# A change to a kernel

A Trainium2 kernel in Tile. Each change is traced through the code before it is run; then its result is given, and at the end why.

## The inputs

From the reference program:

~~~python
D_MODEL = 1024
BATCH = 1
SEQ = 256
DEPTH = 2
D_MLSTM = D_MODEL
N_MLSTM_HEADS = 4
MLSTM_HEAD_DIM = D_MLSTM // N_MLSTM_HEADS
D_CONV = D_MODEL
N_CONV_GROUPS = 8
D_MIX = D_MLSTM + D_CONV
D_IN_PROJ = 2 * D_MLSTM + 2 * D_CONV
MLSTM_CONV_K = 4
CONFORMER_CONV_K = 31
CHUNK = 128
D_FF = 4 * D_MODEL
N_ADA = 6
EPS = 1e-6
DEPTH_2 = 1
MEM_LEN = 256
RMS_EPS = 1e-6
NEG_INF = -1e30
FORCE = 1e6
POOL_WINDOWS = (2, 4, 8, 16)
POOL_GROUPS = len(POOL_WINDOWS)
POOL_GROUP_DIM = D_MODEL // 8
POOL_WIDTH = POOL_GROUPS * POOL_GROUP_DIM
NSA_HEADS = 16
NSA_KV_HEADS = 4
NSA_GROUP = NSA_HEADS // NSA_KV_HEADS
HEAD_DIM = 64
NSA_WIDTH = NSA_HEADS * HEAD_DIM
KV_WIDTH = NSA_KV_HEADS * HEAD_DIM
CMP_LEN = 32
CMP_STRIDE = 16
SEL_BLOCK = 64
N_SELECT = 16
WINDOW = 512
NSA_Q_BLOCK = 64
X_HEADS = 4
X_HEAD_DIM = 128
X_WIDTH = X_HEADS * X_HEAD_DIM
N_BUCKETS = 32
MAX_DISTANCE = 128
PEER_HEADS = 8
N_KEYS = 128
N_EXPERTS = N_KEYS * N_KEYS
PEER_QDIM = 256
PEER_HALF = PEER_QDIM // 2
def setup_inputs(seed=0):
    out = dict(first_inputs(seed))
    for name, value in second_inputs(seed + 1).items():
        if name != "x":
            out[name + "_2"] = value
    return out
def setup_inputs(seed=0):
    import zlib
    import numpy as np
    out = dict(_drawn_inputs(seed))
    spreads = {}
    factors = {'b_conv_m': 5.224,
     'g_mh': 3.716,
     'b_dw': 3.966,
     'g_cn': 2.967,
     'b_cn': 8.0,
     'pe_k_2': 64.0,
     'g_mem_2': 8.0,
     'g_ffn_2': 5.874,
     'rel_bias_2': 3.061,
     'pool_scale_2': 3.895}
    for name, (base, spread) in spreads.items():
        noise = np.random.default_rng([zlib.crc32(name.encode()), seed]).standard_normal(out[name].shape)
        drawn = base * np.exp(spread * noise) if base else spread * noise
        out[name] = __import__('jax').numpy.asarray(drawn.astype(out[name].dtype))
    for name, factor in factors.items():
        out[name] = (out[name] * factor).astype(out[name].dtype)
    return out
~~~

## The kernel

This version passes the check below. Parts that the changes do not touch are left out, as marked.

~~~python
import math
from contextlib import ExitStack
import concourse.bass as bass
import concourse.tile as tile
from concourse import mybir
from concourse._compat import with_exitstack
F32 = mybir.dt.float32
F32R = mybir.dt.float32r
U32 = mybir.dt.uint32
AF = mybir.ActivationFunctionType
OP = mybir.AluOpType
PSUM = bass.MemoryType.PSUM
P = 128
T = 256
D = 1024
KC = 8
L1 = 2
N_B = 101
STORE = 72
EPS = 1e-6
COLS = {}
NCOL = 0
for _l in range(L1):
    for _n, _w in (("b_ada", 48), ("g_pre_mix", 8), ("g_post_mix", 8), ("g_pre_mlp", 8), ("g_post_mlp", 8),
                   ("b_conv_m", 8), ("g_mh", 8), ("b_dw", 8), ("g_cn", 8), ("b_cn", 8),
                   ("w_conv_m", 32), ("w_dw", 256), ("b_gi", 1), ("b_gf", 1)):
        COLS[_n, _l] = (NCOL, _w)
        NCOL += _w
for _n, _w in (("c", 8), ("g_mix_2", 8), ("pool_scale_2", 4), ("g_mem_2", 8), ("g_ffn_2", 8), ("g_final_2", 8)):
    COLS[_n] = (NCOL, _w)
    NCOL += _w
CONST = {}
NCONST = 0
for _n, _w in (("ident", 128), ("sel_i", 128), ("sel_f", 128), ("sel_b", 512), ("diag", 32), ("has", 1), ("rcnt", 64)):
    CONST[_n] = (NCONST, _w)
    NCONST += _w
class Stream:
    RAW, HI, LO = 4, 4, 3
    def __init__(self, nc, pool):
        self.nc, self.pool = nc, pool
        self.units = []
        self.n_dma = self.n_hi = self.n_lo = self.n_use = 0
        self.raw, self.hi, self.lo = {}, {}, {}
        self.sub = nc.vector
    def add(self, ap):
        self.units.append(ap)
    def pump(self):
        nc, n = self.nc, len(self.units)
        while True:
            moved = False
            while self.n_dma < n and self.n_dma < self.n_lo + self.RAW:
                t = self.pool.tile([P, KC, P], F32, name="wraw", tag="wraw", bufs=self.RAW)
                nc.sync.dma_start(t, self.units[self.n_dma])
                self.raw[self.n_dma] = t
                self.n_dma += 1
                moved = True
            i = self.n_hi
            if i < self.n_dma and i < self.n_use + self.HI:
                self.hi[i] = self.pool.tile([P, KC, P], F32R, name="whi", tag="whi", bufs=self.HI)
                nc.scalar.copy(self.hi[i], self.raw[i])
                self.n_hi += 1
                moved = True
            i = self.n_lo
            if i < self.n_hi and i < self.n_use + self.LO:
                self.lo[i] = self.pool.tile([P, KC, P], F32R, name="wlo", tag="wlo", bufs=self.LO)
                self.sub.tensor_tensor(out=self.lo[i], in0=self.raw.pop(i), in1=self.hi[i].bitcast(F32),
                                       op=OP.subtract)
                self.n_lo += 1
                moved = True
            if not moved:
                break
    def next(self):
        self.pump()
        i = self.n_use
        assert i < self.n_lo
        self.n_use += 1
        return self.hi.pop(i), self.lo.pop(i)
@with_exitstack
def build(ctx: ExitStack, tc: tile.TileContext, A, out, stop=None):
    nc = tc.nc
    ctx.enter_context(tc.manual_schedule())
    ADA = 3.0
    const = ctx.enter_context(tc.tile_pool(name="const", bufs=1))
    wp = ctx.enter_context(tc.tile_pool(name="wp", bufs=1))
    act = ctx.enter_context(tc.tile_pool(name="act", bufs=11))
    sm = ctx.enter_context(tc.tile_pool(name="sm", bufs=2))
    ps = ctx.enter_context(tc.tile_pool(name="ps", bufs=1, space=PSUM))
    dram = ctx.enter_context(tc.tile_pool(name="dram", bufs=1, space=bass.MemoryType.DRAM))
    b1_stack = ExitStack()
    b1 = b1_stack.enter_context(tc.tile_pool(name="b1", bufs=1))
    def big(name, shape=(P, KC, T), dt=F32):
        return act.tile(list(shape), dt, name=name, tag="act")
    def small(name, n=T, bufs=2):
        return sm.tile([P, n], F32, name=name, tag=name, bufs=bufs)
    def mm_bank():
        return ps.tile([P, 512], F32, name="mm", tag="mm", bufs=2)
    def aux_bank():
        return ps.tile([P, 512], F32, name="aux", tag="aux", bufs=2)
    def acc_bank():
        return ps.tile([P, 512], F32, name="acc", tag="acc", bufs=4)
    mm = nc.tensor.matmul
    sc = nc.scalar
    ve = nc.vector
    cols = const.tile([P, NCOL], F32, name="cols")
    nc.sync.dma_start(cols, A["cols"])
    def col(name, l=None, i=0, n=1):
        o, w = COLS[(name, l)] if l is not None else COLS[name]
        return cols[:, o + i:o + i + n]
    x = const.tile([P, KC, T], F32, name="x")
    nc.sync.dma_start(x, A["xT"])
    cst = const.tile([P, NCONST], F32, name="cst")
    nc.sync.dma_start(cst, A["cst"])
    def cc(name, i=0, n=None):
        o, w = CONST[name]
        return cst[:, o + i:o + i + (n or w)]
    ident = cc("ident")
    eps = const.tile([P, 1], F32, name="eps")
    nc.gpsimd.memset(eps, EPS)
    ones = {}
    for d in (1, 128, 256):
        ones[d] = const.tile([P, P], F32, name=f"ones{d}")
        nc.gpsimd.memset(ones[d], 1.0 / d)
    table = [None]
    def tab(name):
        if table[0] != name:
            sc.preload_act_table_set(name)
            table[0] = name
    LNEXP, SILU, EXP = "natural_log_exp_and_others", "silu_and_others", "exp_and_others"
    pending = []
    def flush():
        while pending:
            pending.pop(0)()
    def split_chunk(src, hi, lo):
        sc.copy(hi, src)
        pending.append(lambda: ve.tensor_tensor(out=lo, in0=src, in1=hi.bitcast(F32), op=OP.subtract))
    later = []
    def run_later():
        while later:
            later.pop(0)()
    bgq, fillq = [], []
    credit = [0.0]
    def bg(budget):
        credit[0] += budget
        while bgq and credit[0] > 0:
            try:
                credit[0] -= next(bgq[0]) or 1.0
            except StopIteration:
                bgq.pop(0)
        if not bgq:
            credit[0] = 0.0
    def fill(n):
        while n > 0 and fillq:
            try:
                next(fillq[0])
                n -= 1
            except StopIteration:
                fillq.pop(0)
    def finish(g):
        for _ in g:
            pass
    ws = Stream(nc, wp)
    def three(o, hi, lo, rhs, start, stop):
        xh, xl = rhs
        mm(o, hi, xh, start=start, stop=False)
        mm(o, hi, xl, start=False, stop=False)
        mm(o, lo, xh, start=False, stop=stop)
    def unit(rhs, o, start, stop):
        flush()
        hi, lo = ws.next()
        for k in range(KC):
            three(o, hi[:, k, :], lo[:, k, :], rhs[k], start and k == 0, stop and k == KC - 1)
            if k == 3:
                run_later()
    def unit_pair(rhs, outs):
        flush()
        w = [ws.next() for _ in outs]
        for k in range(KC):
            for o, (hi, lo) in zip(outs, w):
                three(o, hi[:, k, :], lo[:, k, :], rhs[k], k == 0, k == KC - 1)
            if k == 3:
                run_later()
    def pairs(hi, lo):
        return [(hi[:, k, :], lo[:, k, :]) for k in range(KC)]
    def sum_acc(o, sq, k):
        mm(o[:, :T], ones[1], sq, start=k == 0, stop=k == KC - 1)
    def rstd_of(o):
        r = small("rs_r")
        tab(LNEXP)
        sc.activation(r, o[:, :T], AF.Ln, bias=eps, scale=1.0 / D)
        sc.activation(r, r, AF.Exp, scale=-0.5)
        return r
    def sumsq(src):
        o = aux_bank()
        for k in range(KC):
            q = small("sq", bufs=2)
            sc.activation(q, src[:, k, :], AF.Square)
            sum_acc(o, q, k)
        return o
# ... lines 199 to 213 left out
    def premod(l, g, isc):
        s = b1.tile([P, KC], F32, name="premod", tag="premod", bufs=2)
        ve.scalar_tensor_tensor(out=s, in0=mods[l][:, isc * 8:isc * 8 + 8], scalar=1.0, in1=col(g, l, n=8),
                                op0=OP.add, op1=OP.mult)
        return s
    def gated(l, g, igt):
        s = b1.tile([P, KC], F32, name="gated", tag="gated", bufs=2)
        ve.tensor_tensor(out=s, in0=mods[l][:, igt * 8:igt * 8 + 8], in1=col(g, l, n=8), op=OP.mult)
        return s
    def evict_y(o, y, k, gcol, so):
        q = small("sq", bufs=2)
        sc.activation(q, o, AF.Square)
        sc.activation(y[:, k, :], o, AF.Identity, scale=gcol[:, k:k + 1])
        later.append(lambda: sum_acc(so, q, k))
    def residual(y, so):
        run_later()
        r = rstd_of(so)
        fill(2)
        o = aux_bank()
        for k in range(KC):
            t = small("ta", bufs=3)
# ... lines 235 to 243 left out
    csil = const.tile([P, KC], F32, name="csil")
    sc.activation(csil, col("c", n=8), AF.Silu)
    crep = const.tile([P, KC, 32], F32, name="crep")
    ve.tensor_copy(crep, csil[:, :, None].to_broadcast([P, KC, 32]))
    mods = [const.tile([P, 48], F32, name=f"mod{l}") for l in range(L1)]
    def ada(l, part, bank, ahead, eng):
        wt = {}
        def load(n):
            if n < 4:
                wt[n] = big("wada", (P, 2, D))
                eng.dma_start(wt[n], A["w_ada"][l, 2 * n * P:2 * (n + 1) * P, part * D:(part + 1) * D].rearrange(
                    "(a p) d -> p a d", a=2))
        for n in range(ahead):
            load(n)
        yield ADA
        o = bank()
        for n in range(4):
            w = wt.pop(n)
            for a in range(2):
                for g in range(4):
                    mm(o[32 * g:32 * g + 32, 0:T], crep[:, 2 * n + a, :], w[:, a, g * T:(g + 1) * T],
                       start=n == 0 and a == 0, stop=n == 3 and a == 1, tile_position=(0, 32 * g))
            load(n + ahead)
            yield ADA
        row = b1.tile([P, 512], F32, name="wide", tag="wide", bufs=3)
        sc.copy(row[:, 0:T], o[:, 0:T])
        yield 1.0
        tr = bank()
        for b in range(2):
            nc.tensor.transpose(tr[:, b * P:(b + 1) * P], row[:, b * P:(b + 1) * P], ident)
        m = mods[l][:, part * 8:(part + 1) * 8]
        src = tr[:, 0:T].rearrange("p (b g r) -> p g b r", b=2, g=4)[:, :, :, 0]
        ve.tensor_tensor(out=m.rearrange("p (g b) -> p g b", b=2), in0=src,
                         in1=col("b_ada", l, part * 8, 8).rearrange("p (g b) -> p g b", b=2), op=OP.add)
        yield 1.0
    rvd = dram.tile([16, 384], F32, name="rvd")
    def bias_rows():
        relx = b1.tile([33, 16], F32, name="relx")
        nc.gpsimd.memset(relx[32:33, :], -1e30)
        nc.sync.dma_start(relx[0:32, :], A["rel"])
        oh = b1.tile([P, 512], F32, name="wide", tag="wide", bufs=3)[0:33, 0:384]
        nc.sync.dma_start(oh, A["buckets"])
        o = aux_bank()
        mm(o[0:16, 0:384], relx, oh, start=True, stop=True)
        rv = b1.tile([P, 512], F32, name="wide", tag="wide", bufs=3)[0:16, 0:384]
        ve.tensor_copy(rv, o[0:16, 0:384])
        nc.gpsimd.dma_start(rvd, rv)
    memo = {}
    def memory_prep():
        mt = big("mem")
        nc.gpsimd.dma_start(mt, A["memT"])
        yield
        o = aux_bank()
        for k in range(KC):
            q = small("sq", bufs=2)
# ... lines 299 to 310 left out
            split_chunk(t, hi[:, k, :], lo[:, k, :])
            if k % 2:
                yield
        memo["h"] = pairs(hi, lo)
        memo["kv"] = big("mkv", (P, 2, 4, T))
        yield
    def memory_keys():
        for c in range(4):
            o = mm_bank()
            hi, lo = ws.next()
            for k in range(KC):
                three(o[:, :T], hi[:, k, :], lo[:, k, :], memo["h"][k], k == 0, k == KC - 1)
                if k % 2:
                    yield
            sc.copy(memo["kv"][:, 0, c, :], o[:, :T])
    def memory_values():
        outs = [mm_bank(), mm_bank()]
        for _ in token_major(memo["h"], outs, 4, 512):
            yield
        for s in range(2):
            sc.copy(memo["kv"][:, 1, 2 * s:2 * s + 2, :].rearrange("p a b -> p (a b)"), outs[s])
    def token_major(rhs, outs, n_units, n):
        per = 1024 // n
        for u in range(n_units):
            hi, lo = ws.next()
            h2 = hi.rearrange("p a b -> p (a b)")
            l2 = lo.rearrange("p a b -> p (a b)")
            for s in range(2):
                for i in range(per):
                    k = u * per + i
                    xh, xl = rhs[k][0][:, s * P:(s + 1) * P], rhs[k][1][:, s * P:(s + 1) * P]
                    wh, wl = h2[:, i * n:(i + 1) * n], l2[:, i * n:(i + 1) * n]
                    o = outs[s][:, 0:n]
                    mm(o, xh, wh, start=k == 0, stop=False)
                    mm(o, xh, wl, start=False, stop=False)
                    mm(o, xl, wh, start=False, stop=k == KC - 1)
                    if n == 512 or i % 2:
                        yield
    if stop is None or stop < 2:
        for l in range(L1 if stop is None else stop + 1):
            for u in range(54):
                ws.add(A["wA"][l, u])
            if l == 1 and stop is None:
                for u in range(4):
                    ws.add(A["wB"][u])
            for u in range(54, 118):
                ws.add(A["wA"][l, u])
    if stop is None or stop >= 2:
        for u in range(4 if stop is None else 0, N_B):
            ws.add(A["wB"][u])
        for j in range(STORE):
            ws.add(A["pu"][j])
        for j in range(P):
            if j + STORE < P:
                ws.add(A["pu"][j + STORE])
            ws.add(A["pv"][:, j, :].rearrange("i (c d) -> i c d", c=KC))
    apad = [b1.tile([P, 288], F32, name=f"apad{i}") for i in range(2)]
    xpad = [b1.tile([P, 3 + T], F32, name=f"xpad{i}") for i in range(3)]
    for t in apad + xpad:
        nc.gpsimd.memset(t, 0.0)
    cvd = [dram.tile([D, 288], F32, name=f"cvd{l}") for l in range(L1)]
    def layer(l, xo):
        h = modulated(x, xo, premod(l, "g_pre_mix", 1), mods[l][:, 0:8], l == 0)
        tab(SILU)
        wg = b1.tile([P, 24, 32], F32, name="wg", tag="wg", bufs=1)
        nc.gpsimd.dma_start(wg, A["wg"][l])
        if l == 0:
            bgq.extend(ada(0, n, acc_bank, 2, nc.gpsimd) for n in (2, 3, 4))
        else:
            bgq.extend(ada(1, n, acc_bank, 2, nc.gpsimd) for n in (2, 3, 4, 5))
        win = {}
        def conv_load(c):
            if c >= KC:
                return
            r = b1.tile([P, 4, 284], F32, name="cwin", tag="cwin", bufs=2)
            src = cvd[l][:, :]
            for j in range(4):
                nc.sync.dma_start(r[32 * j:32 * j + 32],
                                    bass.AP(tensor=src.tensor, offset=src.offset + c * P * 288 + j,
                                            ap=[[288, 32], [32 * 288, 4], [1, 284]]))
            t = b1.tile([P, 32, 32], F32, name="ctap", tag="ctap", bufs=2)
            nc.gpsimd.tensor_tensor(out=t, in0=col("w_dw", l, c * 32, 32)[:, :, None].to_broadcast([P, 32, 32]),
                                    in1=cc("diag")[:, None, :].to_broadcast([P, 32, 32]), op=OP.mult)
            win[c] = (r, t)
        def conv31(c):
            o = aux_bank()
            r, t = win.pop(c)
            for k in range(8):
                for g in range(4):
                    mm(o[32 * g:32 * g + 32, 0:T], t[:, g * 8 + k, :], r[:, g, 4 * k:4 * k + T], start=k == 0,
                       stop=k == 7, tile_position=(0, 32 * g))
                if k % 2:
                    yield
            conv_load(c + 2)
            sc.activation(cv[:, c, :], o[:, 0:T], AF.Identity, bias=col("b_dw", l, c), scale=0.5)
        def conv_norm(c2):
            mu = aux_bank()
            cp2 = cv[:, 2 * c2:2 * c2 + 2, :].rearrange("p a b -> p (a b)")
            mm(mu, ones[128], cp2, start=True, stop=True)
            ve.tensor_tensor(out=cp2, in0=cp2, in1=mu, op=OP.subtract)
            sq = b1.tile([P, 512], F32, name="wide", tag="wide", bufs=3)
            sc.activation(sq, cp2, AF.Square)
            yield
            mm(mu, ones[128], sq, start=True, stop=True)
            s2 = b1.tile([P, 512], F32, name="wide", tag="wide", bufs=3)
            tab(LNEXP)
            sc.activation(s2, mu, AF.Ln, bias=eps)
            sc.activation(s2, s2, AF.Exp, scale=-0.5)
            ve.tensor_tensor(out=cp2, in0=cp2, in1=s2, op=OP.mult)
            yield
        for c in range(KC):
            ob, oa = mm_bank(), mm_bank()
            if c == 0:
                unit_pair(h, [ob[:, :T], oa[:, :T]])
            else:
                unit(h, ob[:, :T], True, True)
            sg = small("sg")
            sc.activation(sg, ob[:, :T], AF.Tanh, scale=0.5)
            bg(1)
            if c:
                unit(h, oa[:, :T], True, True)
            ap = apad[c % 2]
            ve.scalar_tensor_tensor(out=ap[:, 30:286], in0=sg, scalar=1.0, in1=oa[:, :T], op0=OP.add, op1=OP.mult)
            nc.gpsimd.dma_start(cvd[l][c * P:(c + 1) * P, :], ap)
            bg(1)
        conv_load(0)
        conv_load(1)
        xms = {}
        xmh, xml = big("xm_h", dt=F32R), big("xm_l", dt=F32R)
        xch, xcl = big("xc_h", dt=F32R), big("xc_l", dt=F32R)
        def conv4(c):
            t = small("ta", bufs=3)
            xm = xms.pop(c)
            sc.activation(t, xm[:, 0:T], AF.Identity, scale=col("w_conv_m", l, c * 4), bias=col("b_conv_m", l, c))
            for k in range(1, 4):
                ve.scalar_tensor_tensor(out=t, in0=xm[:, k:k + T], scalar=col("w_conv_m", l, c * 4 + k), in1=t,
                                        op0=OP.mult, op1=OP.add)
            xc = small("tb", bufs=3)
            sc.activation(xc, t, AF.Silu)
            split_chunk(xc, xch[:, c, :], xcl[:, c, :])
        sz = big("sz")
        hg = b1.tile([P, KC], F32, name="hg", tag="hg", bufs=2)
        ve.tensor_scalar(hg, col("g_mh", l, n=8), 0.5, None, op0=OP.mult)
        for c in range(KC):
            o = mm_bank()
            unit(h, o[:, :T], True, True)
            xm = xms[c] = xpad[c % 3]
            sc.copy(xm[:, 3:], o[:, :T])
            split_chunk(xm[:, 3:], xmh[:, c, :], xml[:, c, :])
            if c:
                conv4(c - 1)
            bg(1)
            o = mm_bank()
            unit(h, o[:, :T], True, True)
            sc.activation(sz[:, c, :], o[:, :T], AF.Tanh, scale=0.5)
            sc.activation(sz[:, c, :], sz[:, c, :], AF.Identity, scale=hg[:, c:c + 1], bias=hg[:, c:c + 1])
            bg(1)
        conv4(KC - 1)
        bg(1000)
        cv = big("cv")
        for c in range(KC):
            bgq.append(conv31(c))
            if c % 2:
                bgq.append(conv_norm(c // 2))
        flush()
        v = big("v", (P, 2, 4, 256))
        vsum = b1.tile([P, 2, 4], F32, name="vsum", tag="vsum", bufs=1)
        for hp in range(2):
            hi, lo = ws.next()
            for j in range(2):
                hd = 2 * hp + j
                for s in range(2):
                    o = mm_bank()
                    for k in range(2):
                        xh = xmh[:, hd * 2 + k, s * P:(s + 1) * P]
                        xl = xml[:, hd * 2 + k, s * P:(s + 1) * P]
                        wi = (j * 2 + k) * 2
                        wh = hi[:, wi:wi + 2, :].rearrange("p a b -> p (a b)")
                        wl = lo[:, wi:wi + 2, :].rearrange("p a b -> p (a b)")
                        mm(o[:, :T], xh, wh, start=k == 0, stop=False)
                        mm(o[:, :T], xh, wl, start=False, stop=False)
                        mm(o[:, :T], xl, wh, start=False, stop=k == 1)
                    sc.activation(v[:, s, hd, :], o[:, :T], AF.Copy, accum_out=vsum[:, s, hd:hd + 1])
        vT = big("vT")
        def transpose_v(c2):
            o = aux_bank()
            for j in range(2):
                c = 2 * c2 + j
                for s in range(2):
                    nc.tensor.transpose(o[:, j * T + s * P:j * T + (s + 1) * P],
                                        v[:, s, c // 2, (c % 2) * P:(c % 2 + 1) * P], ident)
            ve.tensor_copy(vT[:, 2 * c2:2 * c2 + 2, :].rearrange("p a b -> p (a b)"), o)
        q, kk = big("q"), big("k")
        n = 0
        for dst in (q, kk):
            for hp in range(2):
                hi, lo = ws.next()
                for j in range(2):
                    hd = 2 * hp + j
                    for m in range(2):
                        o = mm_bank()
                        for k in range(2):
                            wi = (j * 2 + k) * 2 + m
                            three(o[:, :T], hi[:, wi, :], lo[:, wi, :],
                                  (xch[:, hd * 2 + k, :], xcl[:, hd * 2 + k, :]), k == 0, k == 1)
                        sc.copy(dst[:, hd * 2 + m, :], o[:, :T])
                transpose_v(n)
                n += 1
        go = aux_bank()
        for i in (4, 5, 2, 3, 0, 1):
            for g in range(4):
                n = i * 4 + g
                src = (q, kk, vT)[n // 8][:, n % 8, :]
                mm(go[32 * g:32 * g + 32, :T], wg[:, n, :], src, start=i == 4, stop=i == 1,
                   tile_position=(0, 32 * g))
        rows = big("rows")
        gsb = rows[:, 0, :]
        ve.tensor_copy(gsb, go[:, :T])
        bg(1)
        gp = aux_bank()
        mm(gp[:, 0:T], cc("sel_f"), gsb, start=True, stop=True)
        mm(gp[:, T:], cc("sel_i"), gsb, start=True, stop=True)
        fg, ig, ft = rows[:, 1, :], rows[:, 2, :], rows[:, 3, :]
        bcum, rr, mx, emt = rows[:, 4, :], rows[:, 5, :], rows[:, 6, :], rows[:, 7, :]
        tab(LNEXP)
        sc.activation(ft, gp[:, 0:T], AF.Abs, bias=col("b_gf", l))
        sc.activation(ft, ft, AF.Exp, scale=-1.0)
        sc.activation(ft, ft, AF.Ln, bias=1.0)
        ve.tensor_scalar(fg, gp[:, 0:T], col("b_gf", l), 0.0, op0=OP.add, op1=OP.min)
        ve.tensor_scalar(ig, gp[:, T:], col("b_gi", l), None, op0=OP.add)
        ss = []
        def scores(hd):
            so = acc_bank()
            ss.append(so)
            for k in range(2):
                kc = hd * 2 + k
                mm(so[:, 0:T], kk[:, kc, 0:P], q[:, kc, :], start=k == 0, stop=k == 1)
            for k in range(2):
                kc = hd * 2 + k
                mm(so[:, T:384], kk[:, kc, P:], q[:, kc, P:], start=k == 0, stop=k == 1)
# ... lines 551 to 556 left out
        bg(2)
        rT = aux_bank()
        for s in range(2):
            nc.tensor.transpose(rT[:, s * P:(s + 1) * P], rr[:, s * P:(s + 1) * P], ident)
        ve.tensor_tensor_scan(mx, one_row, rr, 0.0, op0=OP.mult, op1=OP.max)
        negm = b1.tile([P, 512], F32, name="wide", tag="wide", bufs=3)[:, 0:384]
        ve.tensor_scalar(negm[:, 0:T], mx, -1.0, None, op0=OP.mult)
        ve.tensor_scalar(negm[:, T:], mx[:, P:], -1.0, None, op0=OP.mult)
        rc = b1.tile([P, 2, 4], F32, name="rc", tag="rc", bufs=1)
        ve.tensor_copy(rc, rT[:, 0:T].rearrange("p (s h r) -> p s h r", s=2, h=4)[:, :, :, 0])
        ve.tensor_tensor(out=emt, in0=bcum, in1=mx, op=OP.add)
        nv = b1.tile([P, 2, 4], F32, name="nv", tag="nv", bufs=1)
# ... lines 569 to 571 left out
        def weights(hd):
            wb = mm_bank()
            mm(wb[:, 0:384], cc("sel_b", hd * P, P), negm, start=True, stop=True)
            w = b1.tile([P, 384], F32, name="mw", tag="mw", bufs=2)
            tab(LNEXP)
            sc.activation(w[:, 0:T], wb[:, 0:T], AF.Exp, bias=rc[:, 0, hd:hd + 1])
            sc.activation(w[:, T:], wb[:, T:384], AF.Exp, bias=rc[:, 1, hd:hd + 1])
            for o in (0, T):
                nc.gpsimd.affine_select(w[:, o:o + P], w[:, o:o + P], pattern=[[1, P]], compare_op=OP.is_ge,
                                        fill=0.0, base=0, channel_multiplier=-1)
            wts.append(w)
        weights(0)
        sc.activation(emt, emt, AF.Exp, scale=-1.0)
        den = aux_bank()
        nsb = big("nsb")
        for hd in range(4):
            for s in range(2):
                ve.tensor_scalar(v[:, s, hd, :], v[:, s, hd, :], nv[:, s, hd:hd + 1], None, op0=OP.add)
            sw = b1.tile([P, 384], F32, name="msw", tag="msw", bufs=2)
# ... lines 591 to 594 left out
            bg(1)
            no = acc_bank()
            for e in range(2):
                mm(no[:, e * T:(e + 1) * T], v[:, 0, hd, e * P:(e + 1) * P], sw[:, 0:T], start=True, stop=False)
                mm(no[:, e * T + P:(e + 1) * T], v[:, 1, hd, e * P:(e + 1) * P], sw[:, T:], start=False, stop=True)
            mm(den[32 * hd:32 * hd + 32, 0:T], ones[1][:, 0:32], sw[:, 0:T], start=True, stop=False,
               tile_position=(0, 32 * hd))
            mm(den[32 * hd:32 * hd + 32, P:T], ones[1][:, 0:32], sw[:, T:], start=False, stop=True,
               tile_position=(0, 32 * hd))
            sq = b1.tile([P, 512], F32, name="wide", tag="wide", bufs=3)
            sc.activation(sq, no, AF.Square)
            ve.tensor_tensor(out=nsb[:, 2 * hd:2 * hd + 2, :], in0=no.rearrange("p (a b) -> p a b", a=2),
                             in1=sz[:, 2 * hd:2 * hd + 2, :], op=OP.mult)
            for e in range(2):
                mm(den[32 * hd:32 * hd + 32, T:], ones[256][:, 0:32], sq[:, e * T:(e + 1) * T], start=e == 0,
                   stop=e == 1, tile_position=(0, 32 * hd))
        dd, vv = rows[:, 0, :], rows[:, 1, :]
        sc.activation(dd, den[:, 0:T], AF.Abs)
        ve.tensor_tensor(out=dd, in0=dd, in1=emt, op=OP.max)
        ve.scalar_tensor_tensor(out=dd, in0=dd, scalar=EPS, in1=dd, op0=OP.mult, op1=OP.mult)
        ve.tensor_tensor(out=vv, in0=den[:, T:], in1=dd, op=OP.add)
        ve.tensor_scalar(vv, vv, 1e18, None, op0=OP.min)
        tab(LNEXP)
        sc.activation(vv, vv, AF.Ln)
        sc.activation(vv, vv, AF.Exp, scale=-0.5)
        bg(4)
        hmh, hml = big("hm_h", dt=F32R), big("hm_l", dt=F32R)
        for hd in range(4):
            o = acc_bank()
            mm(o[:, 0:T], cc("sel_b", hd * P, P), vv, start=True, stop=True)
            for e in range(2):
                c = hd * 2 + e
                ve.tensor_tensor(out=nsb[:, c, :], in0=nsb[:, c, :], in1=o[:, 0:T], op=OP.mult)
                flush()
                split_chunk(nsb[:, c, :], hmh[:, c, :], hml[:, c, :])
            bg(1)
        bg(10000)
        ah, al = big("a_h", dt=F32R), big("a_l", dt=F32R)
        hm = pairs(hmh, hml)
        accs = [acc_bank() for _ in range(4)]
        yo = [accs[m // 2][:, (m % 2) * T:(m % 2 + 1) * T] for m in range(KC)]
        tab(SILU)
        if l == 1 and stop is None:
            bgq.append(memory_prep())
        for m in range(KC):
            unit(hm, yo[m], m % 2 == 0, False)
            sc.activation(cv[:, m, :], cv[:, m, :], AF.Silu, bias=col("b_cn", l, m), scale=col("g_cn", l, m))
            split_chunk(cv[:, m, :], ah[:, m, :], al[:, m, :])
            bg(1)
        if l == 0:
            fillq.append(ada(0, 5, mm_bank, 4, nc.gpsimd))
            fill(1)
        elif stop is None:
            fillq.append(memory_keys())
        gc = gated(l, "g_post_mix", 2)
        y = big("y")
        so = aux_bank()
        for m in range(KC):
            unit(pairs(ah, al), yo[m], False, m % 2 == 1)
            bg(1)
            if m % 2:
                evict_y(yo[m - 1], y, m - 1, gc, so)
                evict_y(yo[m], y, m, gc, so)
        bg(1000)
        xo = residual(y, so)
        h = modulated(x, xo, premod(l, "g_pre_mlp", 4), mods[l][:, 24:32])
        fill(1000)
        accs = [acc_bank() for _ in range(4)]
        yo = [accs[m // 2][:, (m % 2) * T:(m % 2 + 1) * T] for m in range(KC)]
        gc = gated(l, "g_post_mlp", 5)
        so = None
        if l == 0 and stop is None:
            bgq.append(ada(1, 0, aux_bank, 2, nc.gpsimd))
        def square(c, o, fh, fl):
            r = small("ta", bufs=3)
            sc.activation(r, o, AF.Relu)
            f = small("tb", bufs=3)
            sc.activation(f, r, AF.Square)
            split_chunk(f, fh[:, c, :], fl[:, c, :])
        for kg in range(4):
            fh, fl = big("f_h", dt=F32R), big("f_l", dt=F32R)
            for c in range(KC):
                if kg == 0 and c < 2:
                    if c == 0:
                        o2 = [mm_bank()[:, :T] for _ in range(2)]
                        unit_pair(h, o2)
                    square(c, o2[c], fh, fl)
                    continue
                o = mm_bank()
                unit(h, o[:, :T], True, True)
                square(c, o[:, :T], fh, fl)
                bg(1)
            if kg == 3:
                y = big("y")
                so = aux_bank()
                if l == 0:
                    fillq.append(ada(1, 1, mm_bank, 4, nc.gpsimd))
                    fill(1)
                elif stop is None:
                    fillq.append(memory_values())
            for m in range(KC):
                unit(pairs(fh, fl), yo[m], kg == 0 and m % 2 == 0, kg == 3 and m % 2 == 1)
                if kg == 3 and m % 2:
                    evict_y(yo[m - 1], y, m - 1, gc, so)
                    evict_y(yo[m], y, m, gc, so)
        return residual(y, so)
    bias_rows()
    if stop is None or stop < 2:
        parts = [ada(0, n, mm_bank, 4, nc.sync) for n in (1, 0)]
        for g in parts:
            next(g)
        xo = sumsq(x)
        for g in parts:
            finish(g)
        for l in range(L1):
            xo = layer(l, xo)
            fill(1000)
            if stop == l:
                break
    else:
        xo = sumsq(x)
    b1_stack.close()
    if stop is not None and stop < 2:
        nc.sync.dma_start(out, x)
        return
    if stop is not None:
        finish(memory_prep())
        flush()
        finish(memory_keys())
        finish(memory_values())
    wk_stack = ctx.enter_context(ExitStack())
    wk = wk_stack.enter_context(tc.tile_pool(name="wk", bufs=1))
    wcmp = big("wcmp", (P, 2, 16, 64))
    nc.sync.dma_start(wcmp, A["wcmp"])
    pe = wk.tile([P, 2, 16], F32, name="pe")
    nc.sync.dma_start(pe, A["pe"])
    wgrp = wk.tile([P, 4, P], F32, name="wgrp")
    nc.sync.dma_start(wgrp, A["wgrp"])
    src = rvd[:, :]
    tzs = []
    for g2 in range(2):
        tz = big("tz", (P, KC, T))
        nc.sync.dma_start(tz, bass.AP(tensor=src.tensor, offset=src.offset + g2 * 8 * 384,
                                      ap=[[1, P], [384, 8], [1, T]]))
        tzs.append(tz)
    kcz = wk.tile([P, 4, 32], F32, name="kcz")
    nc.gpsimd.memset(kcz, 0.0)
    vcx = wk.tile([P, 2, 4, 32], F32, name="vcx")
    nc.gpsimd.memset(vcx, 0.0)
    vcr = wk.tile([P, 4, 4, 64], F32, name="vcr")
    nc.gpsimd.memset(vcr, 0.0)
    tcm = wk.tile([P, 2, 16, 32], F32, name="tcm")
    nc.gpsimd.memset(tcm, -1e30)
    up = wk.tile([P, 16 + T], F32, name="up")
    nc.gpsimd.memset(up[:, 0:16], 0.0)
    mkv = memo["kv"]
    h = modulated(x, xo, col("g_mix_2", n=8), None)
    tab(EXP)
    kz = big("kz", (P, 4, 512))
    nc.gpsimd.memset(kz, 0.0)
    def tokens(i, outs):
        tok = wk.tile([P, 4, T], F32, name="tok", tag="st", bufs=2)
        for c in range(2):
            for hf in range(2):
                r = slice(64 * hf, 64 * hf + 64)
                sc.copy(tok[0:64, 2 * c + hf, :], outs[c][r, :T])
                ve.tensor_copy(tok[64:128, 2 * c + hf, 0:T - 1], outs[c][r, 1:T])
        blk = wk.tile([P, 16, 4, 15], F32, name="blk", tag="pt", bufs=2)
        for l2 in range(0, 16, 8):
            ve.tensor_tensor(out=blk[:, l2:l2 + 8],
# ... lines 765 to 767 left out
    def compress(i, blk):
        o = aux_bank()
        for l in range(16):
            for hf in range(2):
# ... lines 772 to 780 left out
    def spread_vc():
        tr = aux_bank()
        for gp in range(2):
            nc.tensor.transpose(tr[:, gp * P:(gp + 1) * P], vcx[:, gp].rearrange("p a b -> p (a b)"), ident)
        for r in range(4):
            b = slice(32 * r, 32 * r + 32)
            ve.tensor_copy(vcr[b, r].rearrange("p a b -> p (a b)"), tr[b, 0:T])
# ... lines 788 to 795 left out
    bgs = wk.tile([P, 2, 3, 16], F32, name="bgs")
# ... lines 797 to 800 left out
    def spread_gates():
        tr = aux_bank()
        for t in range(2):
            nc.tensor.transpose(tr[:, t * P:(t + 1) * P], bgT[:, t * P:(t + 1) * P], ident)
        ve.tensor_scalar(bgs.rearrange("p t b h -> p t (b h)"),
                         tr[:, 0:T].rearrange("p (t n) -> p t n", t=2)[:, :, 0:48], 1.0, 0.5, op0=OP.add,
                         op1=OP.mult)
        ve.tensor_scalar(bgs[:, 0, 0, :], bgs[:, 0, 0, :], cc("has"), None, op0=OP.mult)
# ... lines 809 to 822 left out
    pct = wk.tile([P, 4, T], F32, name="pct")
    def cmp_steps(g):
        gp = g // 2
        o = aux_bank()
        for r in range(4):
            mm(o[32 * r:32 * r + 32, 0:T], kcz[:, g, :], q[:, gp * 4 + r, :], start=True, stop=True,
# ... lines 829 to 831 left out
        yield
        tr = aux_bank()
        for t in range(2):
            nc.tensor.transpose(tr[:, t * P:(t + 1) * P], s[:, t * P:(t + 1) * P], ident)
        p = wk.tile([P, 2, 4, 32], F32, name="pc", tag="pc", bufs=2)
# ... lines 837 to 839 left out
        m = wk.tile([P, 2, 4], F32, name="cm", tag="cm", bufs=2)
# ... lines 841 to 849 left out
        yield
        tr = aux_bank()
        for t in range(2):
            nc.tensor.transpose(tr[:, t * P:(t + 1) * P], p[:, t].rearrange("p r c -> p (r c)"), ident)
        sc.copy(pct[:, g, :], tr[:, 0:T])
        yield
    def cmp_all():
        gens = [cmp_steps(g) for g in range(4)]
        for n in range(7):
            for g in range(3, -1, -1):
                if 0 <= n - g < 4:
                    next(gens[g])
            yield
    bgq.append(cmp_all())
    for c in range(4):
        o = mm_bank()
# ... lines 866 to 878 left out
    def cross():
# ... lines 880 to 883 left out
        def c1(t, h2):
            if h2 == 0:
                ps_[t] = (wk.tile([P, 4, T], F32, name="xp", tag="st", bufs=2),
                          wk.tile([P, 4], F32, name="xm4", tag="xm4", bufs=2),
                          wk.tile([P, 4], F32, name="xf4", tag="xf4", bufs=2))
            p, m, f = ps_[t]
            o = acc_bank()
            for j in range(2):
                hd = 2 * h2 + j
# ... lines 893 to 900 left out
        def c2(t):
            p, m, f = ps_[t]
            ve.reciprocal(f, f)
            for hd in range(4):
                ve.tensor_scalar(p[:, hd, :], p[:, hd, :], f[:, hd:hd + 1], None, op0=OP.mult)
        def c3(t, h2):
            p = ps_[t][0]
            tr = aux_bank()
            for j in range(2):
                for mb in range(2):
                    nc.tensor.transpose(tr[:, (j * 2 + mb) * P:(j * 2 + mb + 1) * P],
                                        p[:, 2 * h2 + j, mb * P:(mb + 1) * P], ident)
            sc.copy(pt[:, 2 * h2:2 * h2 + 2, :, t * P:(t + 1) * P].rearrange("p a b t -> p (a b) t"),
                    tr.rearrange("p (a t) -> p a t", a=4))
        def c4(hd):
            o = aux_bank()
            for mb in range(2):
                vv = mkv[:, 1].rearrange("p a b -> p (a b)")[:, mb * 512 + hd * P:mb * 512 + (hd + 1) * P]
                mm(o[:, 0:T], vv, pt[:, hd, mb, :], start=mb == 0, stop=mb == 1)
            split_chunk(o[:, 0:T], xo2[0][:, 0, hd, :], xo2[0][:, 1, hd, :])
# ... lines 921 to 936 left out
        for hd in range(0, 4, 2):
            c4(hd)
            c4(hd + 1)
            yield
    bgq.append(cross())
    vt = wk.tile([P, 2, 2, T], F32, name="vt")
    for br in range(2):
# ... lines 944 to 950 left out
    def att_scores(u):
# ... lines 952 to 954 left out
        st = wk.tile([P, 2, 2, ns], F32, name="st", tag="st", bufs=2)
        for i in range(2):
            hd = g * 4 + rp * 2 + i
            o = acc_bank()
            rhs = kz[:, g, :].rearrange("p (b s) -> p b s", b=2)[:, :, 0:ns]
            mm(o[:, 0:2 * ns], q[:, gp * 4 + rp * 2 + i, tch * P:(tch + 1) * P], rhs, start=True, stop=True)
# ... lines 961 to 964 left out
        m = wk.tile([P, 2, 2], F32, name="sm4", tag="sm4", bufs=3)
        m4 = m.rearrange("p i b -> p (i b)")
        ve.tensor_reduce(m4, s4, axis=mybir.AxisListType.X, op=OP.max, negate=True)
        f = wk.tile([P, 2, 2], F32, name="sf4", tag="sf4", bufs=3)
# ... lines 969 to 972 left out
    def att_scale(u, st, f):
        g, tch, rp = u
        s4 = st.rearrange("p i b s -> p (i b) s")
        f4 = f.rearrange("p i b -> p (i b)")
        ve.reciprocal(f4, f4)
        hd = g * 4 + rp * 2
        ve.tensor_tensor(out=f, in0=f, in1=bgs[:, tch, 1:3, hd:hd + 2].rearrange("p b h -> p h b"), op=OP.mult)
        for n in range(4):
            ve.tensor_scalar(s4[:, n, :], s4[:, n, :], f4[:, n:n + 1], None, op0=OP.mult)
    def att_transpose(u, st):
        g, tch, rp = u
        nb = 2 if tch else 1
        pt = wk.tile([P, 2 * nb, 2, P], F32, name="pt", tag="pt", bufs=2)
        for b2 in range(nb):
            tr = aux_bank()
            for j in range(2):
                br, sb = (b2, j) if nb == 2 else (j, 0)
# ... lines 990 to 995 left out
    def att_values(u, pt):
# ... lines 997 to 999 left out
        r = slice(64 * hf, 64 * hf + 64)
        o = acc_bank()
        for n in range(2 * nb):
            br, sb = (n // 2, n % 2) if nb == 2 else (n, 0)
# ... lines 1004 to 1011 left out
    def attention():
        onhl.extend((big("on_h", dt=F32R), big("on_l", dt=F32R)))
        us = [(g, tch, rp) for g in range(4) for rp in range(2) for tch in (1, 0)]
        n = len(us)
# ... lines 1016 to 1029 left out
    def pool_mix(g, pl):
        o = mm_bank()
        mm(o[:, :T], wgrp[:, g, :], pl, start=True, stop=True)
        t = small("tb", bufs=3)
        sc.activation(t, o[:, :T], AF.Copy, scale=col("pool_scale_2", i=g))
        split_chunk(t, plh[:, g, :], pll[:, g, :])
    for g in range(4):
# ... lines 1037 to 1042 left out
        while d < w:
            b = small("pa", 16 + T, bufs=2)
            ve.tensor_tensor(out=b[:, d:], in0=a[:, d:], in1=a[:, 0:16 + T - d], op=OP.add)
            nc.gpsimd.memset(b[:, 0:d], 0.0)
            a = b
            d *= 2
# ... lines 1049 to 1053 left out
        later.append(lambda g=g, pl=pl: pool_mix(g, pl))
        bg(2)
    bg(1000)
    bgq.append(attention())
    mg = big("mg")
    def merge(br, c, y):
# ... lines 1060 to 1074 left out
    def y_half(rh, rl, key):
        def f(o, c):
            if c % 2 == 0:
                half[key] = ws.next()
            hi, lo = half[key]
            for k in range(4):
                n = (c % 2) * 4 + k
                three(o, hi[:, n, :], lo[:, n, :], (rh[:, k, :], rl[:, k, :]), k == 0, k == 3)
        return f
# ... lines 1084 to 1092 left out
    for c in range(KC):
        merge(1, c, lambda o, c: unit(on, o, True, True))
        split_chunk(mg[:, c, :], mgh[:, c, :], mgl[:, c, :])
    xo = aux_bank()
    def project(c, o):
        ve.scalar_tensor_tensor(out=x[:, c, :], in0=o[:, :T], scalar=0.5, in1=x[:, c, :], op0=OP.mult, op1=OP.add)
        sq = small("sq", bufs=2)
        sc.activation(sq, x[:, c, :], AF.Square)
        later.append(lambda: sum_acc(xo, sq, c))
# ... lines 1102 to 1116 left out
    pp = ctx.enter_context(tc.tile_pool(name="pp", bufs=1))
# ... lines 1118 to 1120 left out
    iota = pp.tile([P, P], F32, name="iota")
    nc.gpsimd.iota(iota, pattern=[[1, P]], base=0, channel_multiplier=0, allow_small_or_imprecise_dtypes=True)
    sv = pp.tile([P, 2, 16, 16], F32, name="sv")
    iu = pp.tile([P, 2, 16, 16], U32, name="iu")
    icol, jcol, gcol = [pp.tile([P, T], F32, name=n) for n in ("icol", "jcol", "gcol")]
    def top16(src, val, idx):
        w = pp.tile([P, T], F32, name="tk", tag="tk", bufs=2)[:, 0:src.shape[-1]]
        ve.max(val[:, 0:8], src)
        ve.max_index(idx[:, 0:8], val[:, 0:8], src)
        ve.match_replace(w, val[:, 0:8], src, -3e38)
        ve.max(val[:, 8:16], w)
        ve.max_index(idx[:, 8:16], val[:, 8:16], w)
    def keys(grp, t, bank):
        for i in range(4):
            hp = grp * 4 + i
            top16(bank[:, i * P:(i + 1) * P], sv[:, t, hp, :], iu[:, t, hp, :])
            yield 1.7
    def route(t):
        X = mybir.AxisListType.X
        fi = pp.tile([P, 16, 16], F32, name="fi", tag="fi", bufs=1)
        ve.tensor_copy(fi, iu[:, t])
        cand = pp.tile([P, 8, 16, 16], F32, name="cand", tag="st8", bufs=2)
# ... lines 1143 to 1146 left out
        best = pp.tile([P, 8, 16], F32, name="best", tag="best", bufs=1)
        pos = pp.tile([P, 2, 8, 16], U32, name="pos", tag="pos", bufs=1)
# ... lines 1149 to 1154 left out
        pf = pp.tile([P, 2, 8, 16], F32, name="pf", tag="pf", bufs=1)
        ve.tensor_copy(pf, pos)
        top = pp.tile([P, 8], F32, name="top", tag="top", bufs=1)
# ... lines 1158 to 1160 left out
        sm8 = pp.tile([P, 8], F32, name="sm8", tag="sm8", bufs=1)
# ... lines 1162 to 1166 left out
        for s in range(2):
            eq = pp.tile([P, 8, 16, 16], F32, name="eq", tag="st8", bufs=2)
# ... lines 1169 to 1177 left out
            yield 2.4
        tr = aux_bank()
        for n, d in enumerate(dst):
            nc.tensor.transpose(tr[:, n * P:(n + 1) * P], d, ident)
# ... lines 1182 to 1184 left out
    NB = 4
    KBUD, UBUD, WCOST = 2.6, 2.6, 1.2
    wd = dram.tile([16, P, P * 16], F32, name="wd")
    def onehots(b):
        oa = pp.tile([P, NB, P], F32, name="oa", tag="oa", bufs=2)
        ob = pp.tile([P, NB, P], F32, name="ob", tag="ob", bufs=2)
        for i in range(NB):
            t = b * NB + i
            ve.tensor_scalar(oa[:, i, :], iota, icol[:, t:t + 1], None, op0=OP.is_equal)
            ve.tensor_scalar(ob[:, i, :], iota, jcol[:, t:t + 1], gcol[:, t:t + 1], op0=OP.is_equal, op1=OP.mult)
        return oa, ob
    wts = {}
    def load_w(jb):
        w = pp.tile([P, 16, 8, 16], F32, name="wt", tag="st8", bufs=2)
        nc.sync.dma_start(w.rearrange("p g j t -> p g (j t)"),
                          wd[:, :, jb * 128:(jb + 1) * 128].rearrange("g p n -> p g n"))
        wts[jb] = w
    def weights():
        nxt = onehots(0)
        stg = None
        for b in range(T // NB):
            oa, ob = nxt
            if b + 1 < T // NB:
                nxt = onehots(b + 1)
            o = aux_bank()
            for i in range(NB):
                mm(o[:, i * P:(i + 1) * P], oa[:, i, :], ob[:, i, :], start=True, stop=True)
            if b % 4 == 0:
                stg = pp.tile([P, P, 16], F32, name="stg", tag="st8", bufs=2)
# ... lines 1214 to 1217 left out
        load_w(0)
    ws.sub = nc.gpsimd
    gens = []
    for grp in range(4):
        while any(g.gi_frame is not None for g in gens[:max(0, 2 * grp - 2)]):
            bg(1)
        banks = [acc_bank(), acc_bank()]
        for i in range(4):
            hp = grp * 4 + i
# ... lines 1227 to 1230 left out
            def score(i=i, hp=hp, qc=qc, banks=banks):
                for t in range(2):
                    mm(banks[t][:, i * P:(i + 1) * P], qc[:, t * P:(t + 1) * P], sk[:, hp, :], start=True, stop=True)
            later.append(score)
            bg(KBUD)
        def select(grp=grp, banks=banks):
            for t in range(2):
                g = keys(grp, t, banks[t])
                gens.append(g)
                bgq.append(g)
        later.append(select)
    later.append(lambda: bgq.extend([route(0), route(1), weights()]))
    store = [big(f"store{i}") for i in range(STORE // 8)]
    def slot(j):
        j %= STORE
        return store[j // 8][:, j % 8, :]
    def u_unit(j):
        o = mm_bank()
        unit(h, o[:, :T], True, True)
        return o
# ... lines 1251 to 1256 left out
    def weighted(j):
        if j % 8 == 0 and j // 8 + 1 < 16:
            load_w(j // 8 + 1)
        w = wts[j // 8][:, :, j % 8, :]
        g = small("ta", bufs=3)
        ve.tensor_tensor(out=g.rearrange("p (a b) -> p a b", a=16), in0=slot(j).rearrange("p (a b) -> p a b", a=16),
                         in1=w, op=OP.mult)
        return g
    def split(g):
        gh = pp.tile([P, T], F32R, name="gh", tag="gh", bufs=2)
        gl = pp.tile([P, T], F32R, name="gl", tag="gl", bufs=2)
        split_chunk(g, gh, gl)
        flush()
        return gh, gl
    accs = [acc_bank() for _ in range(4)]
    yo = [accs[m // 2][:, (m % 2) * T:(m % 2 + 1) * T] for m in range(KC)]
    nxt = split(weighted(0))
    for j in range(P):
# ... lines 1275 to 1282 left out
        for c in range(KC):
            mm(yo[c], hi[:, c, :], gh, start=j == 0 and c % 2 == 0, stop=False)
            mm(yo[c], lo[:, c, :], gh, start=False, stop=False)
            mm(yo[c], hi[:, c, :], gl, start=False, stop=j == P - 1 and c % 2 == 1)
    xo = aux_bank()
    for c in range(KC):
        ve.tensor_tensor(out=x[:, c, :], in0=x[:, c, :], in1=yo[c], op=OP.add)
# ... lines 1290 to 1298 left out
def layout(inp):
    import numpy as np
    f = {k: np.asarray(v) for k, v in inp.items()}
    def colmat(v, w):
        return v.reshape(w, P).T
    def actT(v):
        return v.reshape(T, KC, P).transpose(2, 1, 0)
    cols = np.zeros((P, NCOL), np.float32)
    def put(name, l, a):
        o, w = COLS[(name, l)] if l is not None else COLS[name]
        cols[:, o:o + w] = a
    for l in range(L1):
        put("b_ada", l, colmat(f["b_ada"][l], 48))
        for n in ("g_pre_mix", "g_post_mix", "g_pre_mlp", "g_post_mlp", "b_conv_m", "g_mh", "b_dw", "g_cn", "b_cn"):
            put(n, l, colmat(f[n][l], 8))
        put("w_conv_m", l, f["w_conv_m"][l].reshape(4, 8, P).transpose(2, 1, 0).reshape(P, 32))
# ... lines 1315 to 1325 left out
    def putc(name, a):
        o, w = CONST[name]
        cst[:, o:o + w] = a
# ... lines 1329 to 1335 left out
    def tiles(w):
        K, M = w.shape
        return w.reshape(K // P, P, M // P, P).transpose(2, 1, 0, 3)
# ... lines 1339 to 1364 left out
    def kvc(i):
        return w2[:, o_kv + 256 * i:o_kv + 256 * (i + 1)]
    def rows(w, n):
        return w.reshape(w.shape[0] * n // 1024 // P, 1024 // n, P, n).transpose(0, 2, 1, 3).reshape(-1, P, KC, P)
    def halves(w):
        t = tiles(w)
        return t.reshape(4, 2, P, 4, P).transpose(0, 2, 1, 3, 4).reshape(4, P, KC, P)
# ... lines 1372 to 1407 left out
def kernel(**inputs):
# ... lines 1409 to 1413 left out
    aps = {n: nc.dram_tensor(n, a.shape, mybir.dt.from_np(a.dtype), kind="ExternalInput").ap()
           for n, a in arrays.items()}
    out = nc.dram_tensor("out", (P, KC, T), F32, kind="ExternalOutput").ap()
# ... lines 1417 to 1421 left out
~~~

## The check

Each version is built for the chip and then run in the instruction-level simulator with its race detector on. The run must end, and the outputs must be finite and agree with the reference within bounds. A version can fail by a data race, a semaphore race, a deadlock, NaN or inf, wrong values, a read of memory that it has not written, or a refusal by the build. The simulator fills memory that was never written with NaN and refuses most reads of bytes that still belong to an earlier tile. Tile gives a tile its slot at its first write; tiles of one tag take their slots in the order in which the code first writes them, while other ready work may be reordered; a deadlock over slots is found when the kernel is built. The race detector takes semaphore waits and drains, with what follows from them, as order. Queue order serves between TensorE's matmuls and transposes, except in the row-tile case below; on another engine it does not order a compute instruction's write after an earlier compute instruction's read, whatever the distance. It also counts as data races, when nothing orders them, two engines on one PSUM bank and 32-partition quadrant, reads included; two matmuls from different row tiles of one tiling mode into one bank and quadrant; and two Pool instructions in which different Q7 cores both read or both write the same 16 partitions, the cores being counted from each operand's start partition. A wait on an engine's compute instruction covers its earlier compute instructions. Most reads of SBUF or PSUM bytes last written under another tensor's name are refused, padding included.

## Change 1, to the kernel above

~~~diff
--- before.py
+++ after.py
@@ -79,7 +79,7 @@
 def build(ctx: ExitStack, tc: tile.TileContext, A, out, stop=None):
     nc = tc.nc
     ctx.enter_context(tc.manual_schedule())
-    ADA = 3.0
+    ADA = 2.8
     const = ctx.enter_context(tc.tile_pool(name="const", bufs=1))
     wp = ctx.enter_context(tc.tile_pool(name="wp", bufs=1))
     act = ctx.enter_context(tc.tile_pool(name="act", bufs=11))
@@ -375,9 +375,9 @@
         wg = b1.tile([P, 24, 32], F32, name="wg", tag="wg", bufs=1)
         nc.gpsimd.dma_start(wg, A["wg"][l])
         if l == 0:
-            bgq.extend(ada(0, n, acc_bank, 2, nc.gpsimd) for n in (2, 3, 4))
+            bgq.extend(ada(0, n, acc_bank, 2, nc.gpsimd) for n in (2, 3))
         else:
-            bgq.extend(ada(1, n, acc_bank, 2, nc.gpsimd) for n in (2, 3, 4, 5))
+            bgq.append(ada(1, 4, acc_bank, 2, nc.gpsimd))
         win = {}
         def conv_load(c):
             if c >= KC:
@@ -438,13 +438,15 @@
         xms = {}
         xmh, xml = big("xm_h", dt=F32R), big("xm_l", dt=F32R)
         xch, xcl = big("xc_h", dt=F32R), big("xc_l", dt=F32R)
-        def conv4(c):
+        def taps(c):
             t = small("ta", bufs=3)
             xm = xms.pop(c)
             sc.activation(t, xm[:, 0:T], AF.Identity, scale=col("w_conv_m", l, c * 4), bias=col("b_conv_m", l, c))
             for k in range(1, 4):
                 ve.scalar_tensor_tensor(out=t, in0=xm[:, k:k + T], scalar=col("w_conv_m", l, c * 4 + k), in1=t,
                                         op0=OP.mult, op1=OP.add)
+            return t
+        def conv4(c, t):
             xc = small("tb", bufs=3)
             sc.activation(xc, t, AF.Silu)
             split_chunk(xc, xch[:, c, :], xcl[:, c, :])
@@ -457,21 +459,23 @@
             xm = xms[c] = xpad[c % 3]
             sc.copy(xm[:, 3:], o[:, :T])
             split_chunk(xm[:, 3:], xmh[:, c, :], xml[:, c, :])
+            bg(1)
             if c:
-                conv4(c - 1)
-            bg(1)
+                conv4(c - 1, t)
             o = mm_bank()
             unit(h, o[:, :T], True, True)
             sc.activation(sz[:, c, :], o[:, :T], AF.Tanh, scale=0.5)
             sc.activation(sz[:, c, :], sz[:, c, :], AF.Identity, scale=hg[:, c:c + 1], bias=hg[:, c:c + 1])
+            t = taps(c)
             bg(1)
-        conv4(KC - 1)
-        bg(1000)
+        conv4(KC - 1, t)
         cv = big("cv")
         for c in range(KC):
             bgq.append(conv31(c))
             if c % 2:
                 bgq.append(conv_norm(c // 2))
+        if l == 0:
+            bgq.append(ada(0, 4, acc_bank, 2, nc.gpsimd))
         flush()
         v = big("v", (P, 2, 4, 256))
         vsum = b1.tile([P, 2, 4], F32, name="vsum", tag="vsum", bufs=1)
@@ -664,7 +668,9 @@
         gc = gated(l, "g_post_mlp", 5)
         so = None
         if l == 0 and stop is None:
-            bgq.append(ada(1, 0, aux_bank, 2, nc.gpsimd))
+            bgq.extend(ada(1, n, aux_bank, 2, nc.gpsimd) for n in (0, 2, 3))
+        elif l == 1:
+            bgq.append(ada(1, 5, aux_bank, 2, nc.gpsimd))
         def square(c, o, fh, fl):
             r = small("ta", bufs=3)
             sc.activation(r, o, AF.Relu)
@@ -685,6 +691,7 @@
                 square(c, o[:, :T], fh, fl)
                 bg(1)
             if kg == 3:
+                bg(1000)
                 y = big("y")
                 so = aux_bank()
                 if l == 0:
@@ -694,6 +701,7 @@
                     fillq.append(memory_values())
             for m in range(KC):
                 unit(pairs(fh, fl), yo[m], kg == 0 and m % 2 == 0, kg == 3 and m % 2 == 1)
+                bg(1)
                 if kg == 3 and m % 2:
                     evict_y(yo[m - 1], y, m - 1, gc, so)
                     evict_y(yo[m], y, m, gc, so)
~~~

### Trace

1. The hunks in order.
   - `ADA` goes from 3.0 to 2.8, the cost an `ada` step reports to `bg`.
   - Layer 0's early queue keeps parts 2 and 3. Layer 1's keeps part 4 only. Both use `acc` banks and "act" slots for `wada`.
   - `conv4` is divided into `taps(c)` (tag "ta", `xpad`) and `conv4(c, t)` (tag "tb", `xch`/`xcl`).
   - In the second c loop `bg(1)` moves ahead of `conv4(c - 1, t)`, and `t = taps(c)` comes before the second `bg(1)`. `bg(1000)` is removed before `cv`.
   - `ada(0, 4, acc_bank, ...)` is queued behind the `conv31`/`conv_norm` generators.
   - The MLP queue of layer 0 becomes parts 0, 2, 3 of `mods[1]` on `aux` banks. Layer 1 gets `ada(1, 5, aux_bank, ...)`.
   - `bg(1000)` is added at kg 3 before `y`, and `bg(1)` after each down-projection unit.

2. Does layer 0 finish parts 2 and 3 without `bg(1000)`? One `ada` yields `ADA` once after its loads, four times in the loop, then 1.0 twice: 5 * 2.8 + 2 = 16. Two cost 32. The first c loop grants 2 per trip, so 16, and the second grants 16, in total 32. A step runs while credit is positive. The last working step starts at cost 31 under a budget of 32, so the transposes and the write of `mods[0]` part 3 are emitted at c = 7. At most an exhausted generator stays queued, and it emits nothing.

3. The `taps`/`conv4` division.
   - At c = 0 `if c:` skips `conv4`, and `t = taps(0)` reads `xpad[0]`, written by `sc.copy(xm[:, 3:], ...)`, with columns 0 to 2 from the memset.
   - At c = 1 `conv4(0, t)` applies Silu to that tile. At c = 3 `xpad[0]` is rewritten, after `taps(0)` and after the pending subtract that the next `unit` flushed.
   - After the loop `conv4(KC - 1, t)` takes `taps(7)`, and `flush()` emits its low part before `xcl` is read.
   - Tag "ta" has three slots and one tile is carried over, so nothing waits in a circle.

4. Act slots with `cv` allocated earlier in code. In the second loop `h` holds 2, `xm` 2, `xc` 2, `sz` 1 and `wada` at most 3, which is 10 of 11. The `ada` work is over before `cv` (step 2), so the move adds no live tile.

5. When does `ada(0, 4)` run? Eight `conv31` cost 4 each and four `conv_norm` cost 2 each, 40 in all ahead of it. The printed grants after that are 1 + 2 + 4 + 4 + 4 = 15. Lines 551 to 556 are left out, yet `bg(10000)` finishes the queue in any case. At that call `cv`, `nsb`, `hmh`, `hml` are live, and two or three `wada` fit. Its `acc` banks are requested before `accs = [acc_bank() for _ in range(4)]`, so the four long-lived accumulators do not block it. `premod(0, "g_pre_mlp", 4)` comes later in code and finds part 4 written.

6. The MLP of layer 0: three generators cost 48. Grants: kg 0 gives 6 + 8, kg 1 and kg 2 give 16 each, kg 3 gives 8 before `bg(1000)`, 54 in all. The parts end before `so = aux_bank()`. Each `ada` takes one `aux` slot for `o` and one for `tr` in turn, which two slots allow. Act use is `h` 2, `f` 2 (an old pair is released by matmuls already issued) and `wada` up to 3. At kg 3 `y` and the four `wada` of part 1 fit beside `f`. No cycle shows.

7. PSUM bank conflicts: the column tiles of `ada` write quadrants 32g of one bank, all from row tile 0, and each `ada` bank is its own tile. The added `bg(1)` between accumulating units does not touch the `acc` banks of `yo`, because the MLP generators use `aux`. Accumulation groups stay undisturbed; the Trainium skill's PSUM page says a `first_mm` clears bits only in its own bank and the quadrants it writes.

8. Who writes each part of `mods[1]` before its first reader?
   - Part 0: in layer 0's MLP. Part 1: `ada(1, 1, mm_bank, 4, ...)` through `fillq`, finished by the time of `fill(1000)` after the layer. Both precede `premod(1, "g_pre_mix", 1)` and `mods[1][:, 0:8]`.
   - Parts 2 and 3: layer 0's MLP, ahead of `gated(1, "g_post_mix", 2)` and `mods[1][:, 24:32]`.
   - Part 4: cost 16 against 32 in layer 1's c loops, ahead of `premod(1, "g_pre_mlp", 4)`.
   - Part 5: the reader is `gc = gated(l, "g_post_mlp", 5)`, which reads `mods[l][:, igt * 8:igt * 8 + 8]`, columns 40 to 47. Is it written by then?

9. In layer 1 the order of the code is `fill(1000)`, the `accs`, `gc = gated(l, "g_post_mlp", 5)`, `so = None`, and only then `elif l == 1: bgq.append(ada(1, 5, aux_bank, 2, nc.gpsimd))`. `gated` is no deferred closure: it issues `ve.tensor_tensor(out=s, in0=mods[l][:, 40:48], ...)` at the call. The generator's first step runs at the first `bg(1)` of kg 0, c = 2, and its write of `mods[1][:, 40:48]` comes several steps later. Tile orders accesses as traced, so the later write is made to wait for the read, never the reverse.

10. Could another line fill those columns? `mods` tiles are `const.tile([P, 48], ...)` with no memset, and the only printed write is in `ada`. The old code ran part 5 in layer 1's early queue and drained it. The diff removes that call and, beyond the one in step 9, has no other `ada(1, 5)`. In layer 0 part 5 is finished by the time of `fill(1000)`, ahead of `gated`, so only layer 1 is hit. `modulated` is partly left out, but it is handed `mods[l][:, 24:32]`, a read of part 3. Columns 40 to 47 of `mod1` belong to a single-slot constant pool and are bytes never written.

11. Act slots in layer 1's MLP, for an earlier build failure: `h` 2, `f` 2, the memory pair 2, `mkv` 1 and `wada` up to 3 make 10 of 11. `bg(1000)` precedes `y` and `memory_values`. No deadlock precedes the read.

12. Weighing: the build should find no cycle, and the printed lines show no race. The unwritten read in step 9 is certain on every schedule. NaN through `gc`, `y` and `x` would be its consequence, so the forecast names the read of never-written memory as the fault, with NaN as its visible symptom.

Verdict before the run: it reads memory that it has not written, or goes out of bounds (chance of passing: 3 in 100).

### Result

The version read memory that it had not written, or went out of bounds.

~~~text
RuntimeError: Attempt to read data for sbuf tensor mod1_97 (id: 16) accessed memory that's uninitialized
~~~

## Trying a fix

Step 9 found this fault: `mod1_97` is `mods[1]`, and `gated(1, "g_post_mlp", 5)` reads its columns 40 to 47 before part 5 is queued. The repair must issue that read after the generator drains; `gc` is first needed in `evict_y` at kg 3.

~~~diff
--- before.py
+++ after.py
@@ -666,5 +666,4 @@
         accs = [acc_bank() for _ in range(4)]
         yo = [accs[m // 2][:, (m % 2) * T:(m % 2 + 1) * T] for m in range(KC)]
-        gc = gated(l, "g_post_mlp", 5)
         so = None
         if l == 0 and stop is None:
@@ -693,4 +692,5 @@
             if kg == 3:
                 bg(1000)
+                gc = gated(l, "g_post_mlp", 5)
                 y = big("y")
                 so = aux_bank()
~~~

The `bg(1000)` at kg 3 exceeds the 16 that part 5 costs, so `mods[1][:, 40:48]` is written before `gated` reads it, and `evict_y` comes later. In layer 0 part 5 is already finished by the time of `fill(1000)`. The "gated" tag keeps two slots and gains no tile. A fault hidden behind the first stop, such as a slot cycle or a race in the rescheduled `ada` work, remains the risk; the counts of live "act" tiles and banks show none. Chance of passing: 88 in 100.

The patched version passed the check.

The pass confirms that deferring `gc` to kg 3 removes the refused read, in the simulator; the patched version was not run on a chip. The patch cures the fault: `gated` now reads columns that part 5 has written. It keeps the whole change and gives up only the early place of one small vector multiply. The new queues, the `taps` division and the added `bg` calls passed together, and none was tested alone.

## Why change 1 failed

Deciding rule, from the code and the check: a read that needs the data of a write must follow that write in trace order, and ordering by dependency cannot move a later write ahead of the read.

In the passing kernel part 5 stood in layer 1's early queue, drained by the `bg(1000)` before `cv = big("cv")`, well ahead of `gated`. A chip would be harmed as well: by the code, the gate would be built from whatever the columns held, not from the modulation (not run).

The trace in hindsight. Steps 9 and 10 decided it: the call order in layer 1, and the absence of any other printed writer of columns 40 to 47. Recounted and agreeing: 16 per `ada`, 32 granted for layer 0's two parts, 40 queued ahead of `ada(0, 4)`, 15 printed grants, 54 against 48 in layer 0's MLP.

Step 12 is false in "with NaN as its visible symptom": the run stopped with a refused read of uninitialized memory, and no NaN was reported.

The pass of the patched version settles the doubts over slots, banks and the `taps` division in steps 3 to 7 and 11, for the simulator alone. Steps 4, 6 and 11 count `h` and the memory tiles partly from left-out lines of `modulated` and `memory_prep`.

To carry over. When background work that fills part of a tile is moved to a later queue, find every read of that part, in a direct call or in deferred work, and check that it is emitted after the write is certain to have been emitted.
